# A change to a kernel

A Trainium2 kernel in raw Bass for eight cores. Each change is traced through the code before it is run; then its result is given, and at the end why.

## The inputs

From the reference program:

~~~python
D_MODEL = 1024
BATCH = 4
SEQ = 4096
DEPTH = 1
GRID_W = 64
NA_HEADS = 8
NA_HEAD_DIM = 64
NA_WIDTH = NA_HEADS * NA_HEAD_DIM
NA_WIN_ROWS = 8
NA_WIN_COLS = 16
F_GROUPS = 4
F_GROUP_DIM = 128
F_WIDTH = F_GROUPS * F_GROUP_DIM
MEM_TOKENS = 256
MEM_HEADS = 4
MEM_HEAD_DIM = 128
MEM_WIDTH = MEM_HEADS * MEM_HEAD_DIM
N_BRANCHES = 3
D_FF = 4 * D_MODEL
IN_WIDTH = 3 * NA_WIDTH + F_WIDTH + MEM_WIDTH + N_BRANCHES * D_MODEL
EPS = 1e-6
NEG_INF = -1e30
def setup_inputs(seed: int = 0) -> dict:
    key = jax.random.key(seed)
    ks = jax.random.split(key, 20)
    f32 = jnp.float32
    def w(k, shape, fan_in):
        return jax.random.normal(k, shape, f32) * (fan_in ** -0.5)
    def gain(k, n):
        return 1.0 + 0.02 * jax.random.normal(k, (n,), f32)
    return {
        "x": jax.random.normal(ks[0], (BATCH, SEQ, D_MODEL), f32),
        "mem": jax.random.normal(ks[1], (BATCH, MEM_TOKENS, D_MODEL), f32),
        "norm1_g": gain(ks[2], D_MODEL),
        "w_in": w(ks[3], (D_MODEL, IN_WIDTH), D_MODEL),
        "b_gate": 0.01 * jax.random.normal(ks[4], (N_BRANCHES * D_MODEL,), f32),
        "na_q_g": gain(ks[5], NA_HEAD_DIM),
        "na_k_g": gain(ks[6], NA_HEAD_DIM),
        "na_rpb": 0.1 * jax.random.normal(ks[7], (NA_HEADS, 2 * NA_WIN_ROWS - 1, 2 * NA_WIN_COLS - 1), f32),
        "w_na_o": w(ks[8], (NA_WIDTH, D_MODEL), NA_WIDTH),
        "w_f": w(ks[9], (F_WIDTH, D_MODEL), F_WIDTH),
        "mem_norm_g": gain(ks[10], D_MODEL),
        "w_mem_kv": w(ks[11], (D_MODEL, 2 * MEM_WIDTH), D_MODEL),
        "mem_q_g": gain(ks[12], MEM_HEAD_DIM),
        "mem_k_g": gain(ks[13], MEM_HEAD_DIM),
        "w_mem_o": w(ks[14], (MEM_WIDTH, D_MODEL), MEM_WIDTH),
        "w_out": w(ks[15], (D_MODEL, D_MODEL), D_MODEL),
        "norm2_g": gain(ks[16], D_MODEL),
        "w_ff1": w(ks[17], (D_MODEL, D_FF), D_MODEL),
        "w_ff2": w(ks[18], (D_FF, D_MODEL), D_FF),
    }
~~~

## The kernel

This version passes the check below. Parts that the changes do not touch are left out, as marked.

~~~python
from contextlib import ExitStack
import numpy as np
import ml_dtypes
import concourse.bass as bass
import concourse.mybir as mybir
from concourse.bass_utils import run_bass_kernel_spmd
F32 = mybir.dt.float32
BF16 = mybir.dt.bfloat16
AF = mybir.ActivationFunctionType
ALU = mybir.AluOpType
EPS = 1e-6
NEG = -1e30
D = 1024
SEQ = 4096
NOWN = 2048
NFR = 18
NA_NCH = 13
def na_band(tl):
    if tl < 2:
        return 0, 4, 4 * tl
    return tl - 2, 5, 8
V_G1, V_G2, V_GM, V_BG, V_QG, V_KG, V_MQG, V_MKG = 0, 8, 16, 24, 48, 49, 50, 51
NVEC = 64
NBLK = 17
MEM_BLK = 5
def _mixed(*lists):
    return [it for its in zip(*lists) for it in its]
def _tb(kind, tb):
    return [(kind, tb, hp) for hp in range(4)]
def _vt(t0, n=4):
    return [("v", t, 0) for t in range(t0, t0 + n)]
ITEMS = (_vt(0) + _tb("k", 0) + _tb("q", 0) + _mixed(_vt(4), _tb("k", 1), _tb("q", 1))
         + [("mk", 0, 0), ("mv", 0, 0), ("mk", 0, 2), ("mv", 1, 0)] + _mixed(_vt(8), _tb("k", 2), _tb("q", 2))
         + _mixed(_tb("q", 3)[:3], _tb("k", 3)[:3], _vt(12, 3)) + [("q", 3, 3), ("k", 3, 3), ("k", 4, 0), ("v", 15, 0), ("k", 4, 2)]
         + _vt(16, 2))
NORMED = [i for i, it in enumerate(ITEMS) if it[0] in ("k", "q", "mk")]
UNIT = {i: u for u, i in enumerate(NORMED)}
NU1 = len(NORMED)
LAST_MEM = ITEMS.index(("mv", 1, 0))
LAST_Q = ITEMS.index(("q", 3, 3))
SLOTS = [("f", i) for i in range(30)] + [("q", 0), ("f", 30), ("q", 1), ("f", 31)]
SUMS_AFTER = {0: 1, 5: 2, 9: 3, 13: 4, 17: 5, 21: 6, 24: 7, 26: 8, 28: 9, 31: 10, 34: 11, 37: 12, 40: 13, 43: 14, 46: 15, 49: 16}
SQ_AFTER = {3: 2, 7: 3, 10: 4, **{i: n + 1 for i, n in SUMS_AFTER.items() if 4 <= n < NBLK - 1}}
CAST_AFTER = {1: 1, 6: 2}
WU_AFTER, QZ_AFTER = (34, 41), 53
def h_block(n):
    return n if n < MEM_BLK else n - 1
def is_pair(it):
    return it[0] == "mk" or (it[0] == "k" and it[1] == 4)
BIAS_AT = len(ITEMS) - 4
def blocks_needed(it):
    kind, a, b = it
    if kind in ("mk", "mv"):
        return MEM_BLK + 1
    last = a // 2 if kind == "v" else min(2 * a + 1, 8)
    return (last if last < MEM_BLK else last + 1) + 1
SB = [0]
for _n in range(64):
    SB.append(SB[-1] + (na_band(_n % 16)[1] + 1) // 2)
SCORE_BANKS, OUT_BANKS = (0, 1, 2, 7), (3, 4)
H0, H1 = slice(0, 64), slice(64, 128)
HT_OFF = 0
R1_OFF = 32768
KT_OFF, VA_OFF, QT_OFF = R1_OFF, R1_OFF + 9216, R1_OFF + 18576
KM_OFF, VM_OFF = R1_OFF + 26768, R1_OFF + 27792
W0 = R1_OFF + 28816
ARENA = W0 + 43008
def build():
    nc = bass.Bass("TRN2", target_bir_lowering=False)
    def dram(n, s, d, kind="ExternalInput"):
        return nc.dram_tensor(n, s, d, kind=kind).ap()
    xt_d = dram("xT", [16, 128, 2048], F32)
    memt_d = dram("memT", [128, 2048], F32)
    wqkv_d = dram("w_qkv", [3, 128, 8, 512], F32)
    wu_d = dram("w_u", [128, 8, 512], F32)
    wmq_d = dram("w_mq", [128, 8, 512], F32)
    wg_d = dram("w_gate", [8, 128, 4096], F32)
# ... lines 78 to 82 left out
    vecs_d = dram("vecs", [128, NVEC], F32)
    nab_d = dram("nabias", [4, 128, 2 * NA_NCH, 128], F32)
    tab_d = dram("ftab", [128, 32, 128], BF16)
    cst_d = dram("consts", [128, 4, 128], BF16)
    cwf_d = dram("wftab", [128, 11, 128], BF16)
    xsc_d = dram("xscratch", [64, 2, 32, 512], BF16, kind="Internal")
    y = dram("y", [4, 128, 8, 512], F32, kind="ExternalOutput")
    def wview(w):
        return w.rearrange("(k p) c -> p k c", p=128)
    st = ExitStack()
    with st:
        def sb(n, s, d):
            return st.enter_context(nc.sbuf_tensor(n, s, d))
        def sem(n):
            return st.enter_context(nc.semaphore(n))
        ar = sb("arena", [128, ARENA], BF16)
        def reg(off, n):
            return ar[:, off:off + n]
        def regf(off, n):
            return ar[:, off:off + 2 * n].bitcast(F32)
        cst = sb("cst", [128, 4, 128], BF16)
        vec = sb("vec", [128, NVEC], F32)
# ... lines 105 to 107 left out
        ps = [st.enter_context(nc.psum_tensor("ps%d" % i, [128, 512], F32)) for i in range(8)]
        psb = [p[:].bitcast(BF16) for p in ps]
        ident, blk64, ones, row_dft = cst[:, 0, :], cst[:, 1, :], cst[:, 2, :], cst[:, 3, :]
        HT = reg(HT_OFF, 32768).rearrange("p (k t) -> p k t", k=8)
        KT = reg(KT_OFF, 9216).rearrange("p (h t) -> p h t", h=4)
        Va = reg(VA_OFF, NFR * 520).rearrange("p (f h e) -> p f h e", f=NFR, h=8)
        QT = reg(QT_OFF, 8192).rearrange("p (h t) -> p h t", h=4)
        kmT = reg(KM_OFF, 1024).rearrange("p (h t) -> p h t", h=4)
        vm = reg(VM_OFF, 1024).rearrange("p (c d) -> p c d", c=2)
        xb = [regf(W0 + 4096 * i, 2048) for i in range(3)]
        sq = [reg(W0 + 12288 + 2048 * i, 2048) for i in range(2)]
# ... lines 119 to 123 left out
        wqkv = [reg(W0 + 30720 + 4096 * i, 4096).rearrange("p (k c) -> p k c", k=8) for i in range(3)]
# ... lines 125 to 135 left out
        XT = upper.rearrange("p k (j e) -> p k j e", j=4)
# ... lines 137 to 144 left out
        Z = reg(W0 + 16384, 8192).rearrange("p (m t) -> p m t", m=4)
# ... lines 146 to 150 left out
        cwf = reg(R1_OFF + 16384, 11 * 128).rearrange("p (n c) -> p n c", n=11)
# ... lines 152 to 160 left out
        w2s = [reg(o + 4096, 4096).rearrange("p (k c) -> p k c", k=4) for o in ffw]
        aTs = [upper[:, 4 * i:4 * i + 4, :] for i in range(2)]
        WORDER = ((2, 0), (1, 1), (0, 0))
        wst = [regf(o, 4096).rearrange("p (k c) -> p k c", k=8) for o in (W0 + 22528, QT_OFF)]
        def h_rows(k, r0, n):
            return HT[:, k, r0 * 64:(r0 + n) * 64]
        d_cst = sem("d_cst")
        d_x = [sem("d_x%d" % i) for i in range(3)]
        d_xa = sem("d_xa")
        d_wa, d_wb = [sem("d_wa%d" % i) for i in range(3)], [sem("d_wb%d" % i) for i in range(3)]
        v_cw, a_cw = sem("v_cw"), sem("a_cw")
        d_wkv, d_wu = sem("d_wkv"), sem("d_wu")
        a_warm = sem("a_warm")
        v_vec2, v_one = sem("v_vec2"), sem("v_one")
        a_sq, p_ss, a_ln, a_rs, v_h = sem("a_sq"), sem("p_ss"), sem("a_ln"), sem("a_rs"), sem("v_h")
        p_it, v_it = sem("p_it"), sem("v_it")
# ... lines 177 to 179 left out
        p_s, a_e, v_pm, p_o = sem("p_s"), sem("a_e"), sem("v_pm"), sem("p_o")
# ... lines 181 to 188 left out
        d_wf, d_cwf, p_wf, v_wf = sem("d_wf"), sem("d_cwf"), sem("p_wf"), sem("v_wf")
# ... lines 190 to 196 left out
        FOLD = {0: [(0, 0), (1, 1)], 1: [(2, 2), (3, 3)], 2: [(0, 4), (1, 5), (2, 6), (3, 7)], 3: [(1, 8), (2, 9), (3, 10)]}
        FOLD_FIRST, FOLD_AT = {16: (1,), 18: (5,), 19: (7,)}, {15: (0,), 16: (2,), 17: (3, 4), 18: (6,)}
        FOLD_BANK = (5, 5, 5, 6, 5, 6, 5, 6)
        ZUSE = [(0, 0, "a"), (1, 0, "v"), (2, 64, "v"), (2, 0, "v"), (3, 64, "a")]
        RING = (0, 1, 5, 6, 2, 3, 7, 4)
        def z_bank(q):
            return ps[RING[q % 8]]
        def query_bank(i):
            return ps[i - 2 if i in (2, 3) else 5]
        def score_bank(m, c):
            return ps[(2, 7)[c] if m == 0 else c]
        BR = (0, 2, 1)
        def gate_banks(idx):
            return ps[RING[(2 * idx + 4) % 8]], ps[RING[(2 * idx + 5) % 8]]
        def z_taken(e, q):
            b, i = q // 5, q % 5
            if ZUSE[i][2] == "a":
                e.wait_ge(az, 2 * b + (1 if i == 0 else 2))
            else:
                e.wait_ge(vz, 3 * b + i)
        def sync_prog(e):
            def load_wa(n):
                wi, stage = WORDER[n]
                e.dma_start(out=wst[stage][:, 0:4, :], in_=wqkv_d[wi][:, 0:4, :]).then_inc(d_wa[wi], 16)
            def load_wb(n):
                wi, stage = WORDER[n]
                e.dma_start(out=wst[stage][:, 4:8, :], in_=wqkv_d[wi][:, 4:8, :]).then_inc(d_wb[wi], 16)
            def load_block(n):
                src = memt_d if n == MEM_BLK else xt_d[h_block(n)]
                e.dma_start(out=xb[n % 3], in_=src).then_inc(d_x[n % 3], 16)
            wv, wk, wq = (w for w, _ in WORDER)
            e.dma_start(out=xb[0][:, 0:1024], in_=xt_d[0][:, 0:1024]).then_inc(d_xa, 16)
            e.dma_start(out=xb[0][:, 1024:2048], in_=xt_d[0][:, 1024:2048]).then_inc(d_x[0], 16)
            e.wait_ge(d_xa, 16)
            load_wa(0)
            e.wait_ge(d_x[0], 16)
            load_wb(0)
            e.wait_ge(d_wa[wv], 16)
            load_block(1)
            e.wait_ge(d_wb[wv], 16)
            load_wa(1)
            e.wait_ge(d_x[1], 16)
            load_wb(1)
            e.wait_ge(d_wa[wk], 16)
            load_block(2)
            e.wait_ge(d_wb[wk], 16)
            e.wait_ge(v_cw, 1)
            e.wait_ge(a_cw, 1)
            load_wa(2)
            e.wait_ge(d_x[2], 16)
            load_wb(2)
            e.wait_ge(d_wa[wq], 16)
            for n in range(3, NBLK):
                e.wait_ge(v_h, 8 * (n - 2))
                load_block(n)
            e.wait_ge(p_it, len(ITEMS))
            e.dma_start(out=ftab, in_=tab_d).then_inc(d_tab, 16)
            for i in range(32):
                e.wait_ge(a_x, i + 1)
                for c2 in range(2):
                    e.dma_start(out=xsc_d[i + 32 * c2].rearrange("a j e -> (a j) e"), in_=Xr[i % 4][c2 * 64:(c2 + 1) * 64, :]).then_inc(d_xo[i % 4], 16)
            for s in range(4):
                e.wait_ge(d_xo[s], 32 * 8)
            e.wait_ge(p_u, 32)
            for a in range(2):
                e.dma_start(out=upper[a * 64:(a + 1) * 64], in_=xsc_d[:, a].rearrange("c (k j) e -> c k (j e)", k=8)).then_inc(d_xt, 16)
            e.wait_ge(p_o, 64)
            e.dma_start(out=cwf, in_=cwf_d).then_inc(d_cwf, 16)
            def load_x(tb):
                for h in range(2):
                    e.dma_start(out=x1[tb][:, :, h * 256:(h + 1) * 256], in_=xt_d[2 * tb + h].rearrange("p (k t) -> p k t", k=8)).then_inc(d_xr[tb], 16)
            e.wait_ge(v_mo, 16)
            load_x(0)
# ... lines 270 to 281 left out
        def gpsimd_prog(e):
            def square(i):
                if i == 0:
                    e.wait_ge(v_pm, 48)
                e.wait_ge(m_cp, i + 1)
                if i >= 2:
                    e.wait_ge(m_s, i - 1)
                e.tensor_tensor(out=msq[i % 2], in0=mtq[i % 3], in1=mtq[i % 3], op=ALU.mult).then_inc(m_sq, 1)
            e.wait_ge(v_cw, 3)
            e.wait_ge(a_cw, 3)
            e.dma_start(out=wkv, in_=wview(w_mem_kv)).then_inc(d_wkv, 16)
            e.wait_ge(p_it, LAST_MEM + 1)
            e.dma_start(out=wuf, in_=wu_d[:, 0:4, :]).then_inc(d_wu, 16)
            e.wait_ge(v_wu, 4)
            e.dma_start(out=wuf, in_=wu_d[:, 4:8, :]).then_inc(d_wu, 16)
            e.wait_ge(v_wu, 8)
            e.dma_start(out=nab[0], in_=nab_d[0]).then_inc(d_nab[0], 16)
            e.wait_ge(p_it, LAST_Q + 1)
            e.memset(qzf[0].bitcast(F32), 0.0).then_inc(g_qz, 1)
            e.wait_ge(p_it, len(ITEMS))
            e.memset(qzf[1].bitcast(F32), 0.0).then_inc(g_qz, 1)
            for hp in range(1, 4):
                if hp == 1:
                    e.wait_ge(v_it, len(ITEMS))
                    e.wait_ge(v_h, 8 * NBLK)
                else:
                    e.wait_ge(v_pm, 16 * (hp - 1))
# ... lines 309 to 311 left out
            for i in range(3):
                square(i)
            e.wait_ge(p_o, 64)
            e.dma_start(out=wf, in_=w_f.rearrange("(g p) c -> p g c", p=128)).then_inc(d_wf, 16)
            for dc in range(2):
# ... lines 317 to 336 left out
        def wait_bank_read(e, g):
            grp, i = g // 48, g % 48
            if i < 16:
                e.wait_ge(a_rl, 16 * grp + i + 1)
            else:
                e.wait_ge(v_f2, 32 * grp + i - 16 + 1)
        def ff_bank(g):
            return ps[RING[(g + 6) % 8]]
        def out_bank(w):
            return ps[RING[(4 + w % 6) % 8]]
        def sums_bank(tb):
            return ps[RING[2 + tb % 2]]
        def merged_mul(idx):
            return (idx // 3) * 5 + (1, 2, 4)[idx % 3]
        def tensor_prog(e):
            def token_sums(n):
                out = ps[7][:, (n % 2) * 256:(n % 2) * 256 + 256]
                if n == 0:
                    e.wait_ge(a_sq, 1)
                else:
                    e.wait_ge(a_sq, n + 2)
                if n >= 1:
                    e.wait_ge(a_ln, n)
                for k in range(8):
                    if n == 0 and k == 4:
                        e.wait_ge(a_sq, 2)
                    ins = e.matmul(out, lhsT=ones, rhs=sq[n % 2][:, k * 256:(k + 1) * 256], start=(k == 0), stop=(k == 7))
                ins.then_inc(p_ss, 1)
            def head_sums(i):
                u = UNIT[i]
                if u >= 2:
                    e.wait_ge(f_ln, u - 1)
                e.wait_ge(f_sq, u + 1)
                mat = ones if ITEMS[i][0] == "mk" else blk64
                e.matmul(ps[5 + u % 2][:], lhsT=mat, rhs=hsq[u % 2], start=True, stop=True).then_inc(f_s, 1)
            def project(i):
                kind, a, b = it = ITEMS[i]
                out = ps[i % 5][:]
                if i >= 5:
                    e.wait_ge(v_it, i - 4)
                if i > 0:
                    e.wait_ge(v_h, 8 * blocks_needed(it))
                if kind in ("mk", "mv"):
                    e.wait_ge(d_wkv, 16)
                else:
                    n = "vkq".index(kind) + 1
                    e.wait_ge(v_cw, n)
                    if i > 0:
                        e.wait_ge(a_cw, n)
                if is_pair(it):
                    for n in (b, b + 1):
                        half = out[:, (n - b) * 256:(n - b) * 256 + 256]
                        for k in range(8):
                            if kind == "mk":
                                ins = e.matmul(half, lhsT=wkv[:, k, n * 128:(n + 1) * 128], rhs=hm[:, k, :], start=(k == 0), stop=(k == 7))
                            else:
                                ins = e.matmul(half, lhsT=wqkv[1][:, k, n * 128:(n + 1) * 128], rhs=h_rows(k, 32, 4), start=(k == 0), stop=(k == 7))
                    ins.then_inc(p_it, 1)
                    return
                for k in range(8):
                    if i == 0:
                        e.wait_ge(v_h, k + 1)
                        if k == 4:
                            e.wait_ge(a_cw, 1)
                    if kind == "v":
                        ins = e.matmul(out, lhsT=h_rows(k, 2 * a, 2), rhs=wqkv[2][:, k, :], start=(k == 0), stop=(k == 7))
                    elif kind == "mv":
                        ins = e.matmul(out, lhsT=hm[:, k, a * 128:(a + 1) * 128], rhs=wkv[:, k, 512:1024], start=(k == 0), stop=(k == 7))
                    else:
                        w = wqkv["qkv".index(kind)][:, k, b * 128:(b + 1) * 128]
                        ins = e.matmul(out, lhsT=w, rhs=h_rows(k, 8 * a, 8), start=(k == 0), stop=(k == 7))
                ins.then_inc(p_it, 1)
            e.wait_ge(d_cst, 32)
            token_sums(0)
            for i in range(len(ITEMS)):
                project(i)
                if i - 1 in UNIT:
                    head_sums(i - 1)
                if i in SUMS_AFTER:
                    token_sums(SUMS_AFTER[i])
            def slot_in(t, half):
                kind, i = SLOTS[t]
                out = ps[5 + t % 2][:]
# ... lines 420 to 432 left out
                if half == 1:
                    ins.then_inc(p_u if kind == "f" else p_mq, 1)
            def slot_out(t):
                kind, i = SLOTS[t]
                out = ps[5 + t % 2][:]
                if kind == "f":
                    e.wait_ge(v_u, i + 1)
                    e.matmul(out, lhsT=row_dft, rhs=Ur[i % 2], start=True, stop=True).then_inc(p_x, 1)
                else:
                    e.wait_ge(m_sq, i + 1)
                    e.matmul(out, lhsT=ones, rhs=msq[i % 2], start=True, stop=True).then_inc(m_s, 1)
# ... lines 444 to 457 left out
            def outputs(n):
                hp, tl, par = n // 16, n % 16, n % 2
                b0, nb, voff = na_band(tl)
                e.wait_ge(v_pm, n + 1)
                if n >= 2:
                    e.wait_ge(a_ot, n - 1)
                for hh in range(2):
                    for j in range(nb):
                        ins = e.matmul(ps[OUT_BANKS[par]][:, hh * 65:(hh + 1) * 65], lhsT=PTm[n % 3][:, j * 256 + hh * 128:j * 256 + (hh + 1) * 128],
                                       rhs=Va[:, b0 + j, 2 * hp + hh, :], start=(j == 0), stop=(j == nb - 1))
                ins.then_inc(p_o, 1)
            def turn_outputs(n):
                par = n % 2
                e.wait_ge(v_on, n + 1)
                e.transpose(out=psb[OUT_BANKS[par]][:, 512:640], in_=onb[par][:], identity=ident).then_inc(p_ot, 1)
            def query_projection(i):
                h, tb = i // 4, i % 4
                if i in (2, 3):
                    e.wait_ge(a_e, 179 + i)
                elif i == 4:
                    e.wait_ge(m_ln, 2)
                else:
                    e.wait_ge(m_cp, i)
                for k in range(8):
                    ins = e.matmul(query_bank(i)[:], lhsT=wmq[:, k, h * 128:(h + 1) * 128], rhs=h_rows(k, 8 * tb, 8), start=(k == 0), stop=(k == 7))
                ins.then_inc(p_mq, 1)
# ... lines 484 to 616 left out
            def norm_sums(w):
                tb, d = w // 8, w % 8
                if d == 0 and tb >= 2:
                    e.wait_ge(n_ln, tb - 1)
                elif w == 0:
                    e.wait_ge(a_g, 96)
                elif w == 8:
                    e.wait_ge(v_m, 160)
                e.wait_ge(n_sq, w + 1)
                e.matmul(sums_bank(tb)[:], lhsT=ones, rhs=nsq[w % 4], start=(d == 0), stop=(d == 7)).then_inc(n_s, 1)
# ... lines 627 to 672 left out
                    ins.then_inc(p_f2, 1)
        def scalar_prog(e):
            def token_squares(n):
                if n == 0:
                    e.wait_ge(d_xa, 16)
                    e.activation(out=sq[0][:, 0:1024], in_=xb[0][:, 0:1024], func=AF.Square).then_inc(a_sq, 1)
                    e.wait_ge(d_x[0], 16)
                    e.activation(out=sq[0][:, 1024:2048], in_=xb[0][:, 1024:2048], func=AF.Square).then_inc(a_sq, 1)
                    return
                e.wait_ge(d_x[n % 3], 16 * (n // 3 + 1))
                if n >= 2:
                    e.wait_ge(p_ss, n - 1)
                e.activation(out=sq[n % 2], in_=xb[n % 3], func=AF.Square).then_inc(a_sq, 1)
            def token_rstd(n):
                e.wait_ge(p_ss, n + 1)
                if n >= 2:
                    e.wait_ge(v_h, 8 * (n - 1))
                r = rs[n % 2]
                e.activation(out=r, in_=ps[7][:, (n % 2) * 256:(n % 2) * 256 + 256], func=AF.Ln, scale=1.0 / D, bias=EPS).then_inc(a_ln, 1)
                e.wait_ge(a_ln, n + 1)
                e.activation(out=r, in_=r, func=AF.Exp, scale=-0.5).then_inc(a_rs, 1)
            def head_squares(i):
                u = UNIT[i]
                e.wait_ge(p_it, i + 1)
                if u >= 2:
                    e.wait_ge(f_s, u - 1)
                e.activation(out=hsq[u % 2], in_=ps[i % 5][:], func=AF.Square).then_inc(f_sq, 1)
            def head_rstd(i):
                u, t = UNIT[i], tf[UNIT[i] % 2]
                inv = 1.0 / 128 if ITEMS[i][0] == "mk" else 1.0 / 64
                e.wait_ge(f_s, u + 1)
                if u >= 2:
                    e.wait_ge(v_it, NORMED[u - 2] + 1)
                e.activation(out=t, in_=ps[5 + u % 2][:], func=AF.Ln, scale=inv, bias=EPS).then_inc(f_ln, 1)
                e.wait_ge(f_ln, u + 1)
                e.activation(out=t, in_=t, func=AF.Exp, scale=-0.5).then_inc(f_ex, 1)
            def cast_w(n):
                wi, stage = WORDER[n]
                e.wait_ge(d_wb[wi], 16)
                e.activation(out=wqkv[wi][:, 4:8, :], in_=wst[stage][:, 4:8, :], func=AF.Copy).then_inc(a_cw, 1)
            def bias_exp(hp, piece):
                if piece == 0:
                    e.wait_ge(d_nab[hp % 2], 16 * (hp // 2 + 1))
                c = slice(*((0, 7), (7, 14), (14, 20), (20, 26))[piece])
                e.activation(out=nab[hp % 2][:, c, :], in_=nab[hp % 2][:, c, :], func=AF.Exp).then_inc(a_nab, 1)
            e.dma_start(out=cst[:], in_=cst_d).then_inc(d_cst, 16)
            e.dma_start(out=vec[:], in_=vecs_d).then_inc(d_cst, 16)
            e.wait_ge(v_one, 1)
            e.activation(out=vec2[:, 3:4], in_=vec2[:, 2:3], func=AF.Square).then_inc(a_warm, 1)
            token_squares(0)
            token_rstd(0)
            cast_w(0)
            token_squares(1)
            for i in range(len(ITEMS)):
# ... lines 727 to 729 left out
                    head_rstd(i - 1)
                if i in SUMS_AFTER:
                    token_rstd(SUMS_AFTER[i])
                if i in CAST_AFTER:
                    cast_w(CAST_AFTER[i])
                if i in SQ_AFTER:
                    token_squares(SQ_AFTER[i])
                if i >= BIAS_AT:
                    bias_exp(0, i - BIAS_AT)
            def query_ln(u):
                t1 = mtf[u % 2]
                if u >= 2:
                    e.wait_ge(v_mq, u - 1)
                e.wait_ge(m_s, u + 1)
                e.activation(out=t1, in_=ps[5 if u < 2 else 6][:], func=AF.Ln, scale=1.0 / 128, bias=EPS).then_inc(m_ln, 1)
            def query_rstd(u):
                t1 = mtf[u % 2]
                e.wait_ge(m_ln, u + 1)
                e.activation(out=t1, in_=t1, func=AF.Exp, scale=-0.5).then_inc(m_ex, 1)
            for s in range(68):
                if s == 62:
                    query_ln(0)
                if s >= 4:
                    n = s - 4
                    hp, tl, par = n // 16, n % 16, n % 2
                    e.wait_ge(p_ot, n + 1)
                    e.activation(out=oT[:, hp, tl * 128:(tl + 1) * 128], in_=psb[OUT_BANKS[par]][:, 512:640], func=AF.Copy).then_inc(a_ot, 1)
                if s < 64:
                    n, tl, par = s, s % 16, s % 2
# ... lines 759 to 761 left out
                    for bi in range((nb + 1) // 2):
                        use = SB[n] + bi
                        ncol = min(512, (nb - 2 * bi) * 256)
                        e.wait_ge(p_s, use + 1)
                        e.activation(out=PTr[par][:, bi * 512:bi * 512 + ncol], in_=ps[SCORE_BANKS[use % 4]][:, 0:ncol], func=AF.Exp).then_inc(a_e, 1)
                if s == 62:
                    query_rstd(0)
# ... lines 769 to 771 left out
                if s % 2 == 1 and s // 2 < 34 and SLOTS[s // 2][0] == "f":
                    i = SLOTS[s // 2][1]
                    e.wait_ge(p_x, i + 1)
                    if i >= 4:
                        e.wait_ge(d_xo[i % 4], 32 * (i // 4))
                    e.activation(out=Xr[i % 4], in_=ps[5 + s // 2 % 2][:], func=AF.Copy).then_inc(a_x, 1)
                if s // 16 < 3 and s % 16 >= 12:
                    bias_exp(s // 16 + 1, s % 16 - 12)
            for i in range(3, 21):
                if i < 19:
# ... lines 782 to 786 left out
                    for c in range(2):
                        e.wait_ge(p_ms, 2 * m + c + 1)
                        e.activation(out=pt[(2 * m + c) % 4], in_=score_bank(m, c)[:], func=AF.Exp).then_inc(a_me, 1)
                if i >= 5:
                    m = i - 5
# ... lines 792 to 817 left out
            def norm_rstd(tb):
                r = nrs[tb % 2]
                if tb >= 2:
                    e.wait_ge(v_ht, 8 * (tb - 1))
                e.wait_ge(n_s, 8 * tb + 8)
                e.activation(out=r, in_=sums_bank(tb)[:], func=AF.Ln, scale=1.0 / D, bias=EPS).then_inc(n_ln, 1)
                e.wait_ge(n_ln, tb + 1)
                e.activation(out=r, in_=r, func=AF.Exp, scale=-0.5).then_inc(n_rs, 1)
# ... lines 826 to 861 left out
        def vector_prog(e):
            def token_scale(n):
                e.wait_ge(a_rs, n + 1)
                gcol = V_GM if n == MEM_BLK else V_G1
                b = h_block(n)
                for k in range(8):
                    dst = hm[:, k, :] if n == MEM_BLK else HT[:, k, 256 * b:256 * b + 256]
                    e.scalar_tensor_tensor(out=dst, in0=xb[n % 3][:, k * 256:(k + 1) * 256], scalar=vec[:, gcol + k:gcol + k + 1],
                                           in1=rs[n % 2], op0=ALU.mult, op1=ALU.mult).then_inc(v_h, 1)
            def take(i):
                kind, a, b = it = ITEMS[i]
                src = ps[i % 5][:]
                if kind == "v":
                    e.wait_ge(p_it, i + 1)
                    e.tensor_copy(out=Va[:, a, :, 0:64], in_=src.rearrange("p (h d) -> p h d", h=8)).then_inc(v_it, 1)
                    return
                if kind == "mv":
                    e.wait_ge(p_it, i + 1)
                    e.tensor_copy(out=vm[:, a, :], in_=src).then_inc(v_it, 1)
                    return
# ... lines 882 to 894 left out
                if it == ("q", 0, 0):
                    e.wait_ge(v_cw, 2)
                    e.wait_ge(a_cw, 2)
                e.scalar_tensor_tensor(out=dst, in0=src, scalar=gain, in1=t, op0=ALU.mult, op1=ALU.mult).then_inc(v_it, 1)
            e.memset(vec2[:, 2:3], 1.0).then_inc(v_one, 1)
            e.memset(Va[:, :, :, 64:65], 1.0).then_inc(v_one, 1)
            e.wait_ge(d_cst, 32)
            e.tensor_scalar(out=vec2[:, 0:1], in0=vec[:, V_QG:V_QG + 1], scalar1=0.125, scalar2=None, op0=ALU.mult).then_inc(v_vec2, 1)
            e.tensor_scalar(out=vec2[:, 1:2], in0=vec[:, V_MQG:V_MQG + 1], scalar1=float(128 ** -0.5), scalar2=None, op0=ALU.mult).then_inc(v_vec2, 1)
            e.wait_ge(v_vec2, 2)
            e.wait_ge(v_one, 2)
            def fold_wu(half):
                e.wait_ge(d_wu, 16 * (half + 1))
                w = wu[:, 4 * half:4 * half + 4, :]
                A, B = wuf[:, :, 0:256], wuf[:, :, 256:512]
                A4, B4 = A.rearrange("p k (g i) -> p k g i", g=4), B.rearrange("p k (g i) -> p k g i", g=4)
                e.tensor_tensor(out=w[:, :, 0:256], in0=A, in1=B, op=ALU.add).then_inc(v_wu, 1)
                e.tensor_tensor(out=w[:, :, 260:512].rearrange("p k (g i) -> p k g i", g=4), in0=A4[:, :, :, 1:64], in1=B4[:, :, :, 1:64], op=ALU.subtract).then_inc(v_wu, 1)
                e.wait_ge(v_wu, 4 * half + 1)
                e.tensor_copy(out=w[:, :, 0:256:64], in_=A[:, :, 0:256:64]).then_inc(v_wu, 1)
                e.tensor_copy(out=w[:, :, 256:260], in_=B[:, :, 0:256:64]).then_inc(v_wu, 1)
            def copy_queries(hp):
                for hh, pr in enumerate((H0, H1)):
                    e.tensor_copy(out=qzz[hp % 2][pr, :, hh, :], in_=QT[pr, hp, :].rearrange("p (t q) -> p t q", t=16)).then_inc(v_qz, 1)
            def cast_w(n):
                wi, stage = WORDER[n]
                e.wait_ge(d_wa[wi], 16)
                e.tensor_copy(out=wqkv[wi][:, 0:4, :], in_=wst[stage][:, 0:4, :]).then_inc(v_cw, 1)
            cast_w(0)
            token_scale(0)
            for i in range(len(ITEMS)):
# ... lines 926 to 939 left out
            def copy_mem_queries(i, bank):
                e.wait_ge(p_mq, i + 1)
                if i >= 3:
                    e.wait_ge(m_sq, i - 2)
                    e.wait_ge(v_mq, i - 2)
                e.tensor_copy(out=mtq[i % 3], in_=bank[:]).then_inc(m_cp, 1)
            def scale_mem_queries(u):
                e.wait_ge(m_ex, u + 1)
                if u >= 2:
                    e.wait_ge(p_ms, 2 * (u - 1))
                e.wait_ge(m_cp, u + 1)
                e.scalar_tensor_tensor(out=mqb[u % 2], in0=mtq[u % 3], scalar=vec2[:, 1:2], in1=mtf[u % 2], op0=ALU.mult, op1=ALU.mult).then_inc(v_mq, 1)
            for s in range(67):
# ... lines 953 to 960 left out
                if s >= 3:
                    n = s - 3
                    par = n % 2
                    pov = ps[OUT_BANKS[par]][:, 0:130].rearrange("p (h e) -> p h e", h=2)
                    e.wait_ge(p_o, n + 1)
                    e.reciprocal(out=rc[:, 2 * par:2 * par + 2], in_=pov[:, :, 64]).then_inc(v_r, 1)
                    if n >= 2:
# ... lines 968 to 992 left out
            def store_wf(q):
                m, half = q // 2, q % 2
                e.wait_ge(p_wf, q + 1)
                e.tensor_copy(out=Wf2[:, m, half * 512:(half + 1) * 512], in_=ps[FOLD_BANK[q]][:]).then_inc(v_wf, 1)
# ... lines 997 to 1036 left out
            def normed(tb, d):
                e.wait_ge(n_rs, tb + 1)
                e.scalar_tensor_tensor(out=h2T[:, d, tb * 512:(tb + 1) * 512], in0=x1[tb][:, d, :], scalar=vec[:, V_G2 + d:V_G2 + d + 1],
                                       in1=nrs[tb % 2], op0=ALU.mult, op1=ALU.mult).then_inc(v_ht, 1)
# ... lines 1041 to 1061 left out
            def _(e):
                tensor_prog(e)
            @block.scalar
            def _(e):
                scalar_prog(e)
            @block.vector
            def _(e):
                vector_prog(e)
            @block.gpsimd
            def _(e):
                gpsimd_prog(e)
            @block.sync
            def _(e):
                sync_prog(e)
    return nc
def _grid_rows(hf):
    r = np.arange(64)
    return r if hf == 0 else 63 - r
# ... lines 1080 to 1099 left out
def _bf16(a):
    return np.ascontiguousarray(a.astype(np.float32)).astype(ml_dtypes.bfloat16)
def _row_dft(hf):
    out = np.zeros((64, 2, 2, 2, 32))
    r, j = _grid_rows(hf)[:, None], np.arange(32)[None, :]
    ang = 2.0 * np.pi * ((r * j) % 64) / 64.0
    im = -np.sin(ang)
    im[:, 0] = np.where(r[:, 0] % 2 == 0, 1.0, -1.0)
    for c in range(2):
        out[:, c, c, 0] = np.cos(ang)
        out[:, c, c, 1] = im
    return out.reshape(128, 128)
# ... lines 1112 to 1127 left out
def _fold_tables():
    m = np.arange(128)
    nrm = 1.0 / np.sqrt(4096.0 * 128.0)
    full = np.zeros((4, 128, 512))
    for g in range(4):
        for i in range(64):
            full[g, :, g * 64 + i] = np.cos(2.0 * np.pi * ((m * i) % 128) / 128.0) * nrm
        full[g, :, 256 + g] = np.where(m % 2 == 0, 1.0, -1.0) * nrm
        for i in range(1, 64):
            full[g, :, 260 + g * 63 + i - 1] = np.sin(2.0 * np.pi * ((m * i) % 128) / 128.0) * nrm
    pick = [(0, 0), (1, 0), (2, 1), (3, 1), (0, 2), (1, 2), (2, 2), (3, 2), (1, 3), (2, 3), (3, 3)]
    return _bf16(np.stack([full[g][:, c * 128:(c + 1) * 128] for g, c in pick], axis=1))
def _consts(hf):
    c = np.zeros((128, 4, 128))
    c[:, 0] = np.eye(128)
    c[:64, 1, :64] = 1.0
    c[64:, 1, 64:] = 1.0
    c[:, 2] = 1.0
    c[:, 3] = _row_dft(hf)
    return _bf16(c)
def _vecs(norm1_g, norm2_g, mem_norm_g, b_gate, na_q_g, na_k_g, mem_q_g, mem_k_g):
    v = np.zeros((128, NVEC), np.float32)
    v[:, V_G1:V_G1 + 8] = np.asarray(norm1_g, np.float32).reshape(8, 128).T
    v[:, V_G2:V_G2 + 8] = np.asarray(norm2_g, np.float32).reshape(8, 128).T
    v[:, V_GM:V_GM + 8] = np.asarray(mem_norm_g, np.float32).reshape(8, 128).T
    v[:, V_BG:V_BG + 24] = np.asarray(b_gate, np.float32).reshape(24, 128).T
    v[:, V_QG] = np.tile(np.asarray(na_q_g, np.float32), 2)
    v[:, V_KG] = np.tile(np.asarray(na_k_g, np.float32), 2)
    v[:, V_MQG] = np.asarray(mem_q_g, np.float32)
    v[:, V_MKG] = np.asarray(mem_k_g, np.float32)
    return v
def _chunks(w):
    return np.ascontiguousarray(w.reshape(-1, 128, w.shape[1]).transpose(1, 0, 2))
def make_in_maps(x, mem, norm1_g, w_in, b_gate, na_q_g, na_k_g, na_rpb, w_na_o, w_f,
                 mem_norm_g, w_mem_kv, mem_q_g, mem_k_g, w_mem_o, w_out, norm2_g, w_ff1, w_ff2):
    f = lambda a: np.ascontiguousarray(np.asarray(a, np.float32))
    x, mem, w_in, w_ff1, w_ff2 = f(x), f(mem), f(w_in), f(w_ff1), f(w_ff2)
    i = np.arange(64)
    cols = np.concatenate([g * 128 + i for g in range(4)] + [g * 128 + np.where(i == 0, 64, 128 - i) for g in range(4)])
# ... lines 1167 to 1170 left out
        gates = [_chunks(w_in[:, 2560 + br * 1024:2560 + (br + 1) * 1024])[:, :, sl].reshape(128, 1024) for br in range(3)]
        w_gate[dc] = np.concatenate(gates + [na_o[:, :, sl].reshape(128, 512), mem_o[:, :, sl].reshape(128, 512)], axis=1)
    shared = {
        "w_qkv": np.stack([_chunks(w_in[:, 512 * n:512 * (n + 1)]) for n in range(3)]),
        "w_u": _chunks(w_in[:, 1536:2048][:, cols]),
        "w_mq": _chunks(w_in[:, 2048:2560]),
        "w_gate": w_gate,
# ... lines 1178 to 1193 left out
_NC_CACHE = {}
def kernel(**inputs):
    maps = make_in_maps(**inputs)
    if "nc" not in _NC_CACHE:
        _NC_CACHE["nc"] = build()
    nc = _NC_CACHE["nc"]
    res = run_bass_kernel_spmd(nc, maps, core_ids=list(range(8)))
    out = np.zeros((4, SEQ, D), np.float32)
    for c in range(8):
        b, hf = c // 2, c % 2
        own = np.asarray(res.results[c]["y"]).transpose(0, 3, 2, 1).reshape(32, 64, D)
        out[b].reshape(64, 64, D)[_grid_rows(hf)[:32]] = own
    return out
~~~

## The check

Each version is built for the chip and then run in the instruction-level simulator with its race detector on. The run must end, and the outputs must be finite and agree with the reference within bounds. A version can fail by a data race, a semaphore race, a deadlock, NaN or inf, wrong values, a read of memory that it has not written, or a refusal by the build. The simulator fills memory that was never written with NaN and refuses most reads of bytes that still belong to an earlier tile.

## Change 1, to the kernel above

~~~diff
--- before.py
+++ after.py
@@ -29,19 +29,20 @@
     return [(kind, tb, hp) for hp in range(4)]
 def _vt(t0, n=4):
     return [("v", t, 0) for t in range(t0, t0 + n)]
-ITEMS = (_vt(0) + _tb("k", 0) + _tb("q", 0) + _mixed(_vt(4), _tb("k", 1), _tb("q", 1))
-         + [("mk", 0, 0), ("mv", 0, 0), ("mk", 0, 2), ("mv", 1, 0)] + _mixed(_vt(8), _tb("k", 2), _tb("q", 2))
-         + _mixed(_tb("q", 3)[:3], _tb("k", 3)[:3], _vt(12, 3)) + [("q", 3, 3), ("k", 3, 3), ("k", 4, 0), ("v", 15, 0), ("k", 4, 2)]
-         + _vt(16, 2))
+_K1, _Q1, _K2, _Q2, _K3, _Q3 = _tb("k", 1), _tb("q", 1), _tb("k", 2), _tb("q", 2), _tb("k", 3), _tb("q", 3)
+ITEMS = (_vt(0) + _tb("k", 0)[:3] + _vt(4, 1) + _tb("k", 0)[3:] + _vt(5, 1) + _tb("q", 0)[:2] + _vt(6, 1) + _tb("q", 0)[2:] + _vt(7, 1)
+         + _mixed(_K1, _Q1, _vt(8)) + [("mk", 0, 0), ("mv", 0, 0), ("mk", 0, 2), ("mv", 1, 0)]
+         + _mixed(_K2[:2], _Q2[:2], _vt(12, 2)) + _mixed(_K2[2:], _Q2[2:]) + _mixed(_Q3[:2], _K3[:2], _vt(14, 2))
+         + _mixed(_Q3[2:], _K3[2:], [("k", 4, 0), ("k", 4, 2)]) + _vt(16, 2))
 NORMED = [i for i, it in enumerate(ITEMS) if it[0] in ("k", "q", "mk")]
 UNIT = {i: u for u, i in enumerate(NORMED)}
 NU1 = len(NORMED)
 LAST_MEM = ITEMS.index(("mv", 1, 0))
 LAST_Q = ITEMS.index(("q", 3, 3))
 SLOTS = [("f", i) for i in range(30)] + [("q", 0), ("f", 30), ("q", 1), ("f", 31)]
-SUMS_AFTER = {0: 1, 5: 2, 9: 3, 13: 4, 17: 5, 21: 6, 24: 7, 26: 8, 28: 9, 31: 10, 34: 11, 37: 12, 40: 13, 43: 14, 46: 15, 49: 16}
+SUMS_AFTER = {0: 1, 4: 2, 8: 3, 12: 4, 15: 5, 19: 6, 22: 7, 25: 8, 28: 9, 31: 10, 34: 11, 37: 12, 40: 13, 43: 14, 46: 15, 49: 16}
 SQ_AFTER = {3: 2, 7: 3, 10: 4, **{i: n + 1 for i, n in SUMS_AFTER.items() if 4 <= n < NBLK - 1}}
-CAST_AFTER = {1: 1, 6: 2}
+CAST_AFTER = {1: 1, 7: 2}
 WU_AFTER, QZ_AFTER = (34, 41), 53
 def h_block(n):
     return n if n < MEM_BLK else n - 1
@@ -71,7 +72,7 @@
         return nc.dram_tensor(n, s, d, kind=kind).ap()
     xt_d = dram("xT", [16, 128, 2048], F32)
     memt_d = dram("memT", [128, 2048], F32)
-    wqkv_d = dram("w_qkv", [3, 128, 8, 512], F32)
+    wqkv_d = dram("w_qkv", [3, 2, 128, 8, 256], F32)
     wu_d = dram("w_u", [128, 8, 512], F32)
     wmq_d = dram("w_mq", [128, 8, 512], F32)
     wg_d = dram("w_gate", [8, 128, 4096], F32)
@@ -161,12 +162,12 @@
         w2s = [reg(o + 4096, 4096).rearrange("p (k c) -> p k c", k=4) for o in ffw]
         aTs = [upper[:, 4 * i:4 * i + 4, :] for i in range(2)]
         WORDER = ((2, 0), (1, 1), (0, 0))
-        wst = [regf(o, 4096).rearrange("p (k c) -> p k c", k=8) for o in (W0 + 22528, QT_OFF)]
+        wst = [[regf(o + 4096 * h, 2048).rearrange("p (k c) -> p k c", k=8) for h in range(2)] for o in (W0 + 22528, QT_OFF)]
         def h_rows(k, r0, n):
             return HT[:, k, r0 * 64:(r0 + n) * 64]
         d_cst = sem("d_cst")
         d_x = [sem("d_x%d" % i) for i in range(3)]
-        d_xa = sem("d_xa")
+        d_xa = [sem("d_xa%d" % i) for i in range(2)]
         d_wa, d_wb = [sem("d_wa%d" % i) for i in range(3)], [sem("d_wb%d" % i) for i in range(3)]
         v_cw, a_cw = sem("v_cw"), sem("a_cw")
         d_wkv, d_wu = sem("d_wkv"), sem("d_wu")
@@ -215,37 +216,26 @@
             else:
                 e.wait_ge(vz, 3 * b + i)
         def sync_prog(e):
-            def load_wa(n):
+            def load_w(n):
                 wi, stage = WORDER[n]
-                e.dma_start(out=wst[stage][:, 0:4, :], in_=wqkv_d[wi][:, 0:4, :]).then_inc(d_wa[wi], 16)
-            def load_wb(n):
-                wi, stage = WORDER[n]
-                e.dma_start(out=wst[stage][:, 4:8, :], in_=wqkv_d[wi][:, 4:8, :]).then_inc(d_wb[wi], 16)
+                e.dma_start(out=wst[stage][0], in_=wqkv_d[wi, 0]).then_inc(d_wa[wi], 16)
+                e.dma_start(out=wst[stage][1], in_=wqkv_d[wi, 1]).then_inc(d_wb[wi], 16)
+            def load_halves(n):
+                e.dma_start(out=xb[n][:, 0:1024], in_=xt_d[n][:, 0:1024]).then_inc(d_xa[n], 16)
+                e.dma_start(out=xb[n][:, 1024:2048], in_=xt_d[n][:, 1024:2048]).then_inc(d_x[n], 16)
             def load_block(n):
                 src = memt_d if n == MEM_BLK else xt_d[h_block(n)]
                 e.dma_start(out=xb[n % 3], in_=src).then_inc(d_x[n % 3], 16)
-            wv, wk, wq = (w for w, _ in WORDER)
-            e.dma_start(out=xb[0][:, 0:1024], in_=xt_d[0][:, 0:1024]).then_inc(d_xa, 16)
-            e.dma_start(out=xb[0][:, 1024:2048], in_=xt_d[0][:, 1024:2048]).then_inc(d_x[0], 16)
-            e.wait_ge(d_xa, 16)
-            load_wa(0)
-            e.wait_ge(d_x[0], 16)
-            load_wb(0)
-            e.wait_ge(d_wa[wv], 16)
-            load_block(1)
-            e.wait_ge(d_wb[wv], 16)
-            load_wa(1)
-            e.wait_ge(d_x[1], 16)
-            load_wb(1)
-            e.wait_ge(d_wa[wk], 16)
+            e.dma_start(out=cst[:], in_=cst_d).then_inc(d_cst, 16)
+            e.dma_start(out=vec[:], in_=vecs_d).then_inc(d_cst, 16)
+            load_halves(0)
+            load_w(0)
+            load_halves(1)
+            load_w(1)
             load_block(2)
-            e.wait_ge(d_wb[wk], 16)
             e.wait_ge(v_cw, 1)
             e.wait_ge(a_cw, 1)
-            load_wa(2)
-            e.wait_ge(d_x[2], 16)
-            load_wb(2)
-            e.wait_ge(d_wa[wq], 16)
+            load_w(2)
             for n in range(3, NBLK):
                 e.wait_ge(v_h, 8 * (n - 2))
                 load_block(n)
@@ -255,13 +245,13 @@
                 e.wait_ge(a_x, i + 1)
                 for c2 in range(2):
                     e.dma_start(out=xsc_d[i + 32 * c2].rearrange("a j e -> (a j) e"), in_=Xr[i % 4][c2 * 64:(c2 + 1) * 64, :]).then_inc(d_xo[i % 4], 16)
+            e.wait_ge(p_o, 64)
+            e.dma_start(out=cwf, in_=cwf_d).then_inc(d_cwf, 16)
             for s in range(4):
                 e.wait_ge(d_xo[s], 32 * 8)
             e.wait_ge(p_u, 32)
             for a in range(2):
                 e.dma_start(out=upper[a * 64:(a + 1) * 64], in_=xsc_d[:, a].rearrange("c (k j) e -> c k (j e)", k=8)).then_inc(d_xt, 16)
-            e.wait_ge(p_o, 64)
-            e.dma_start(out=cwf, in_=cwf_d).then_inc(d_cwf, 16)
             def load_x(tb):
                 for h in range(2):
                     e.dma_start(out=x1[tb][:, :, h * 256:(h + 1) * 256], in_=xt_d[2 * tb + h].rearrange("p (k t) -> p k t", k=8)).then_inc(d_xr[tb], 16)
@@ -287,8 +277,7 @@
                 if i >= 2:
                     e.wait_ge(m_s, i - 1)
                 e.tensor_tensor(out=msq[i % 2], in0=mtq[i % 3], in1=mtq[i % 3], op=ALU.mult).then_inc(m_sq, 1)
-            e.wait_ge(v_cw, 3)
-            e.wait_ge(a_cw, 3)
+            e.wait_ge(v_cw, 4)
             e.dma_start(out=wkv, in_=wview(w_mem_kv)).then_inc(d_wkv, 16)
             e.wait_ge(p_it, LAST_MEM + 1)
             e.dma_start(out=wuf, in_=wu_d[:, 0:4, :]).then_inc(d_wu, 16)
@@ -351,15 +340,15 @@
         def tensor_prog(e):
             def token_sums(n):
                 out = ps[7][:, (n % 2) * 256:(n % 2) * 256 + 256]
-                if n == 0:
-                    e.wait_ge(a_sq, 1)
+                if n < 2:
+                    e.wait_ge(a_sq, 2 * n + 1)
                 else:
-                    e.wait_ge(a_sq, n + 2)
+                    e.wait_ge(a_sq, n + 3)
                 if n >= 1:
                     e.wait_ge(a_ln, n)
                 for k in range(8):
-                    if n == 0 and k == 4:
-                        e.wait_ge(a_sq, 2)
+                    if n < 2 and k == 4:
+                        e.wait_ge(a_sq, 2 * n + 2)
                     ins = e.matmul(out, lhsT=ones, rhs=sq[n % 2][:, k * 256:(k + 1) * 256], start=(k == 0), stop=(k == 7))
                 ins.then_inc(p_ss, 1)
             def head_sums(i):
@@ -369,20 +358,32 @@
                 e.wait_ge(f_sq, u + 1)
                 mat = ones if ITEMS[i][0] == "mk" else blk64
                 e.matmul(ps[5 + u % 2][:], lhsT=mat, rhs=hsq[u % 2], start=True, stop=True).then_inc(f_s, 1)
+            def wait_weights(kind, half):
+                if kind == "q":
+                    e.wait_ge(v_cw, 3 + half)
+                else:
+                    e.wait_ge((v_cw, a_cw)[half], "vk".index(kind) + 1)
+            def project_half(i, half):
+                wait_weights("v", half)
+                cols = slice(256 * half, 256 * half + 256)
+                for k in range(8):
+                    if i == 0 and half == 0:
+                        e.wait_ge(v_h, k + 1)
+                    ins = e.matmul(ps[i][:, cols], lhsT=h_rows(k, 2 * i, 2), rhs=wqkv[2][:, k, cols], start=(k == 0), stop=(k == 7))
+                if half == 1:
+                    ins.then_inc(p_it, 1)
             def project(i):
                 kind, a, b = it = ITEMS[i]
                 out = ps[i % 5][:]
                 if i >= 5:
                     e.wait_ge(v_it, i - 4)
-                if i > 0:
-                    e.wait_ge(v_h, 8 * blocks_needed(it))
+                e.wait_ge(v_h, 8 * blocks_needed(it))
                 if kind in ("mk", "mv"):
                     e.wait_ge(d_wkv, 16)
                 else:
-                    n = "vkq".index(kind) + 1
-                    e.wait_ge(v_cw, n)
-                    if i > 0:
-                        e.wait_ge(a_cw, n)
+                    wait_weights(kind, 0 if kind == "v" or b < 2 else 1)
+                    if kind == "v":
+                        wait_weights(kind, 1)
                 if is_pair(it):
                     for n in (b, b + 1):
                         half = out[:, (n - b) * 256:(n - b) * 256 + 256]
@@ -394,10 +395,6 @@
                     ins.then_inc(p_it, 1)
                     return
                 for k in range(8):
-                    if i == 0:
-                        e.wait_ge(v_h, k + 1)
-                        if k == 4:
-                            e.wait_ge(a_cw, 1)
                     if kind == "v":
                         ins = e.matmul(out, lhsT=h_rows(k, 2 * a, 2), rhs=wqkv[2][:, k, :], start=(k == 0), stop=(k == 7))
                     elif kind == "mv":
@@ -408,8 +405,13 @@
                 ins.then_inc(p_it, 1)
             e.wait_ge(d_cst, 32)
             token_sums(0)
+            project_half(0, 0)
+            project_half(1, 0)
             for i in range(len(ITEMS)):
-                project(i)
+                if i < 2:
+                    project_half(i, 1)
+                else:
+                    project(i)
                 if i - 1 in UNIT:
                     head_sums(i - 1)
                 if i in SUMS_AFTER:
@@ -673,11 +675,11 @@
                     ins.then_inc(p_f2, 1)
         def scalar_prog(e):
             def token_squares(n):
-                if n == 0:
-                    e.wait_ge(d_xa, 16)
-                    e.activation(out=sq[0][:, 0:1024], in_=xb[0][:, 0:1024], func=AF.Square).then_inc(a_sq, 1)
-                    e.wait_ge(d_x[0], 16)
-                    e.activation(out=sq[0][:, 1024:2048], in_=xb[0][:, 1024:2048], func=AF.Square).then_inc(a_sq, 1)
+                if n < 2:
+                    e.wait_ge(d_xa[n], 16)
+                    e.activation(out=sq[n][:, 0:1024], in_=xb[n][:, 0:1024], func=AF.Square).then_inc(a_sq, 1)
+                    e.wait_ge(d_x[n], 16)
+                    e.activation(out=sq[n][:, 1024:2048], in_=xb[n][:, 1024:2048], func=AF.Square).then_inc(a_sq, 1)
                     return
                 e.wait_ge(d_x[n % 3], 16 * (n // 3 + 1))
                 if n >= 2:
@@ -709,14 +711,12 @@
             def cast_w(n):
                 wi, stage = WORDER[n]
                 e.wait_ge(d_wb[wi], 16)
-                e.activation(out=wqkv[wi][:, 4:8, :], in_=wst[stage][:, 4:8, :], func=AF.Copy).then_inc(a_cw, 1)
+                e.activation(out=wqkv[wi][:, :, 256:512], in_=wst[stage][1], func=AF.Copy).then_inc(a_cw, 1)
             def bias_exp(hp, piece):
                 if piece == 0:
                     e.wait_ge(d_nab[hp % 2], 16 * (hp // 2 + 1))
                 c = slice(*((0, 7), (7, 14), (14, 20), (20, 26))[piece])
                 e.activation(out=nab[hp % 2][:, c, :], in_=nab[hp % 2][:, c, :], func=AF.Exp).then_inc(a_nab, 1)
-            e.dma_start(out=cst[:], in_=cst_d).then_inc(d_cst, 16)
-            e.dma_start(out=vec[:], in_=vecs_d).then_inc(d_cst, 16)
             e.wait_ge(v_one, 1)
             e.activation(out=vec2[:, 3:4], in_=vec2[:, 2:3], func=AF.Square).then_inc(a_warm, 1)
             token_squares(0)
@@ -730,8 +730,8 @@
                     head_rstd(i - 1)
                 if i in SUMS_AFTER:
                     token_rstd(SUMS_AFTER[i])
-                if i in CAST_AFTER:
-                    cast_w(CAST_AFTER[i])
+                if i in CAST_AFTER and CAST_AFTER[i] == 1:
+                    cast_w(1)
                 if i in SQ_AFTER:
                     token_squares(SQ_AFTER[i])
                 if i >= BIAS_AT:
@@ -919,7 +919,10 @@
             def cast_w(n):
                 wi, stage = WORDER[n]
                 e.wait_ge(d_wa[wi], 16)
-                e.tensor_copy(out=wqkv[wi][:, 0:4, :], in_=wst[stage][:, 0:4, :]).then_inc(v_cw, 1)
+                e.tensor_copy(out=wqkv[wi][:, :, 0:256], in_=wst[stage][0]).then_inc(v_cw, 1)
+                if n == 2:
+                    e.wait_ge(d_wb[wi], 16)
+                    e.tensor_copy(out=wqkv[wi][:, :, 256:512], in_=wst[stage][1]).then_inc(v_cw, 1)
             cast_w(0)
             token_scale(0)
             for i in range(len(ITEMS)):
@@ -1171,7 +1174,7 @@
         gates = [_chunks(w_in[:, 2560 + br * 1024:2560 + (br + 1) * 1024])[:, :, sl].reshape(128, 1024) for br in range(3)]
         w_gate[dc] = np.concatenate(gates + [na_o[:, :, sl].reshape(128, 512), mem_o[:, :, sl].reshape(128, 512)], axis=1)
     shared = {
-        "w_qkv": np.stack([_chunks(w_in[:, 512 * n:512 * (n + 1)]) for n in range(3)]),
+        "w_qkv": np.stack([np.stack([_chunks(w_in[:, 256 * n:256 * (n + 1)]) for n in (2 * m, 2 * m + 1)]) for m in range(3)]),
         "w_u": _chunks(w_in[:, 1536:2048][:, cols]),
         "w_mq": _chunks(w_in[:, 2048:2560]),
         "w_gate": w_gate,
~~~

### Trace

1. The diff in order.
 - ITEMS reordered; SUMS_AFTER gets earlier keys for blocks 2 and 4 to 8, and one earlier for 3 as well; CAST_AFTER moves cast 2 from 6 to 7.
 - `w_qkv` becomes [3, 2, 128, 8, 256]; `wst` becomes two contiguous 256-column halves per stage; `d_xa` becomes a list of two.
 - sync: `cst` and `vec` loads come here, blocks 0 and 1 load in halves, most waits between the first loads go; the `cwf` load moves ahead of the `upper` loads.
 - gpsimd: `v_cw` 4 replaces `v_cw` 3 with `a_cw` 3.
 - tensor: new `a_sq` counts, `wait_weights`, `project_half` on ps[0] and ps[1].
 - scalar: squares 0 and 1 in halves, cast of 256:512 for V and K only. vector: cast of 0:256, and both halves of Q.
 - host: `w_qkv` packed to match.

2. ITEMS by hand. 0-3 v0-3; 4-6 k0 heads 0-2; 7 v4; 8 k0/3; 9 v5; 10,11 q0; 12 v6; 13,14 q0; 15 v7; 16-27 mixed k1,q1,v8-11; 28-31 mk,mv,mk,mv; 32-37 k2,q2,v12/13; 38-41 k2,q2; 42-47 q3,k3,v14/15; 48-53 q3,k3,k4; 54,55 v16,v17. That is 56, as before (4+4+4+12+4+12+9+5+2 = 56). Nothing is lost or doubled: k4 has pairs 0 and 2, v runs 0 to 17. LAST_MEM is 31, LAST_Q 51. The last normed item is 53, so `head_sums(53)` runs at i = 54.

3. Can an item need a block whose `token_sums` PE issues only later? `blocks_needed` against the SUMS_AFTER keys: v2 (item 2) needs block 1, key 0. v4 (7): block 2, key 4. v6 (12): block 3, key 8. k1 (16): block 3. v8 (18): block 4, key 12. v10 (24): index 6, key 19. mk (28): block 5, key 15. k2 (32): index 6. v12 (34): index 7, key 22. q3 (42): index 8, key 25. k4 (50) and v16 (54): index 9, key 28. Every key precedes its user.

4. Squares against sums: SQ_AFTER is 3:2, 7:3, 10:4, 12:5, 15:6, 19:7 and so on to 46:16. Block 2 is squared at scalar trip 3 and summed at PE trip 4; block 3 at 7 and 8; block 4 at 10 and 12. `token_squares(n)` waits `p_ss` n-1: block 3 needs 2 (sum at trip 0), block 4 needs 3 (trip 4), block 5 needs 4 (trip 8). All lie earlier.

5. `a_sq`: block 0 gives 1, 2; block 1 gives 3, 4; block 2 gives 5. `token_sums(1)` waits 2*1+1 = 3, then 4 at k = 4; block 2 waits n+3 = 5. The counts match. `d_x[1]` gets 16 from block 1's second half; block 4 waits 16*(4//3+1) = 32, and its load waits `v_h` 16, so no early increment can stand in. The first half has its own `d_xa[1]`. `d_cst` is waited at the full 32, so two DMAs sharing it cannot satisfy it early.

6. The sync waits removed: do the freed loads collide? cst, vec, xb[0], xb[1], xb[2], stage 0 and stage 1 are disjoint and have no earlier user. Stage 0 spans W0+22528 to W0+30720, where `wqkv[0]` begins. Stage 1 is QT_OFF plus 8192 columns, ending at KM_OFF. Only `load_w(2)` reuses a stage, after `v_cw` 1 and `a_cw` 1, the two readers of V's halves. Completion order between these DMAs does not matter, since each is waited at its semaphore's full count, 16, or 32 for the two on `d_cst`; the Trainium skill says only the full count proves the data landed.

7. QT is written by q takes over stage 1. The first q is item 10, ("q", 0, 0), and its take still waits `v_cw` 2 and `a_cw` 2, K's vector and scalar reads. That closes the overlap, and later q takes follow on the same queue.

8. Weight waits. v_cw: V=1, K=2, Q=3 and 4; a_cw: V=1, K=2. `wait_weights` gives v (1 and 1), k heads 0,1 `v_cw` 2, heads 2,3 `a_cw` 2, q 3 or 4. Heads 0,1 are columns 0:256. The k4 pair b = 0 reads columns 0:256, b = 2 reads 256:512, agreeing with `b < 2`. Casts run at trip 1 (K, first used at 4) and 7 (Q, first used at 10); the vector loop's call is left out, though scalar's form shows the keying. Scalar makes only two `a_cw` increments; the printed waits ask at most 2 now.

9. gpsimd drops `a_cw` 3 before `wkv`. If `wkv` lies over stage 0, does scalar's read of V's second half remain ordered? `v_cw` 4 follows `d_wb` of Q, whose DMA sync issued after `a_cw` 1. The chain holds, and `v_cw` 4 covers both Q reads. `wkv`'s address is left out; it cannot share QT, where q results are live by the mk items.

10. `project_half`: PE issues item 0 half 0, item 1 half 0, item 0 half 1, sums(1), item 1 half 1. Item 1 half 0 follows `v_h` 8 and `v_cw` 1; tokens 128:256 lie in block 0. Half 1's start=True clears the whole bank's bits but not data; half 0's group has ended, so its columns stay, as the skill's PSUM page states. Banks 0 and 1 are fresh, and `p_it` rises only after half 1, so take reads whole banks with no conflicting PE write. Order of `p_it` stays 0, 1.

11. Deadlock near trip 7 and 8: head_rstd(6) needs head_sums(6), after project(7), which needs block 2, scaled around vector trip 4. rstd(3) needs project(8) and squares(3), both earlier. `head_rstd` waits the take two units back, at most item j-3 at trip j; the old list had the same run of eight normed items (4-11) with sums at 5 and 9. The vector loop's take lag is not printed.

12. Later constants: `fold_wu` at 34 and 41 needs `p_it` 32, item 31, which precedes. QZ_AFTER 53 needs `g_qz` 1, so `p_it` 52; project(51) needs take(46) only. Head 0's last q is item 42. BIAS_AT is 52, and its table loads after `v_wu` 8, trip 41. No cycle appears; the exact waits inside vector trip 53 are left out.

13. `cwf` covers R1_OFF+16384 to 17792, inside Va. It keeps `p_o` 64, the last Va read. Would `p_o` 64 now block sync? All 32 `a_x` waits already passed, and outputs(63) does not need `upper`, which feeds the later column stage. No.

14. Shapes: `wqkv_d[wi, 0]` is [128, 8, 256] F32 into an F32 view of the same shape, so no cast is needed on sync. Host n = 2m, 2m+1 gives columns 512m to 512m+511 in order. Copies from SBUF F32 to bf16 are legal on both engines.

15. Forecast: no fault was found. The riskiest new access is the `wkv` load without scalar's cast wait, closed by `e.wait_ge(v_cw, 4)` with sync's `e.wait_ge(a_cw, 1)` before `load_w(2)`. Some risk remains in the unprinted vector loop. A pass is expected.

Verdict before the run: it passes the check (chance of passing: 87 in 100).

### Result

The version passed the check. It also gave the right result on a Trainium2 chip.

## Why change 1 passed

A near version failed with a semaphore race:

~~~text
SemaphoreRace: Activation (I-7533) waits for semaphore $104 d_xa >= 16, which can be met by SP (I-12464) (incremented it to 16) and also by SP (I-12468) (incremented it to 32): on hardware the wait may pass after either.
~~~

From that version to this one:

~~~diff
--- before.py
+++ after.py
@@ -168,5 +168,5 @@
         d_cst = sem("d_cst")
         d_x = [sem("d_x%d" % i) for i in range(3)]
-        d_xa = sem("d_xa")
+        d_xa = [sem("d_xa%d" % i) for i in range(2)]
         d_wa, d_wb = [sem("d_wa%d" % i) for i in range(3)], [sem("d_wb%d" % i) for i in range(3)]
         v_cw, a_cw = sem("v_cw"), sem("a_cw")
@@ -222,5 +222,5 @@
                 e.dma_start(out=wst[stage][1], in_=wqkv_d[wi, 1]).then_inc(d_wb[wi], 16)
             def load_halves(n):
-                e.dma_start(out=xb[n][:, 0:1024], in_=xt_d[n][:, 0:1024]).then_inc(d_xa, 16)
+                e.dma_start(out=xb[n][:, 0:1024], in_=xt_d[n][:, 0:1024]).then_inc(d_xa[n], 16)
                 e.dma_start(out=xb[n][:, 1024:2048], in_=xt_d[n][:, 1024:2048]).then_inc(d_x[n], 16)
             def load_block(n):
@@ -677,5 +677,5 @@
             def token_squares(n):
                 if n < 2:
-                    e.wait_ge(d_xa, 16 * (n + 1))
+                    e.wait_ge(d_xa[n], 16)
                     e.activation(out=sq[n][:, 0:1024], in_=xb[n][:, 0:1024], func=AF.Square).then_inc(a_sq, 1)
                     e.wait_ge(d_x[n], 16)
~~~

The place most easily broken is the start of `sync_prog`. The change removes the waits that spaced the first loads, so the first-half loads of blocks 0 and 1 are now in flight together. With one `d_xa`, scalar's wait for 16 could be met by either of them. That is the message: the wait `d_xa >= 16` "can be met by SP (I-12464)" and "also by SP (I-12468)". These are the `load_halves(0)` and `load_halves(1)` first halves, the only increments of that semaphore.

In this version `.then_inc(d_xa[n], 16)` and `e.wait_ge(d_xa[n], 16)` give each load its own semaphore, so 16 means that this block's half has landed. The Trainium skill's DMA page gives the same rule: one semaphore per in-flight slot, since another DMA's engine completions can fill the count. `d_x[n]` was already separate per buffer, and its next load, block 3 or 4, waits for `v_h` first.

Stage reuse also holds: `load_w(2)` follows `e.wait_ge(v_cw, 1)` and `e.wait_ge(a_cw, 1)`, the two readers of V's halves.

`d_cst` still takes two loads, but its readers wait for the full 32.

The trace in hindsight. The forecast was right. Step 5 decided it: "The first half has its own `d_xa[1]`" is the line the near version lacked, though step 15 ranked the `wkv` load as riskiest instead.

Step 1 says SUMS_AFTER gets "earlier keys for blocks 2 and 4 to 8, and one earlier for 3 as well". Block 8's key moves 26 to 25, block 3's 9 to 8, so 2 to 8 are all earlier and that holds. Step 11's "the same run of eight normed items (4-11)" is false: items 4 to 11 are all normed in the old list only, and the new list has v items at 7 and 9.

Steps 8, 11 and 12 rested on the unprinted vector loop, and step 9 on the unprinted address of `wkv`; the pass settles these for the simulator, and the separate chip run gave the right result.

To carry over. When a change removes the waits between DMA loads so that two are in flight at once, check that no wait for a partial total sits on a semaphore both increment: give each load its own, or wait only for the full sum.
